# The ScalarE step that seeds the Newton refinement of the shared per-token RMSNorm factor

A Trainium2 kernel in Tile, reviewed for correctness before it was run.

## The reference

~~~python
import jax, jax.numpy as jnp
from jax import lax
import numpy as np
D_MODEL = 1024
BATCH = 1
SEQ = 512
DEPTH = 1
DEC_BATCH = 8
DEC_SEQ = 8
PAST_LEN = 4096
PAGE_SIZE = 128
D_MIX = D_MODEL
LRU_WIDTH = D_MIX // 2
LRU_HEADS = 8
LRU_HEAD_DIM = LRU_WIDTH // LRU_HEADS
LRU_C = 8.0
CONV_W = 4
POOL_WIDTH = D_MIX - LRU_WIDTH
POOL_WINDOWS = (2, 4, 8, 16)
POOL_GROUPS = len(POOL_WINDOWS)
POOL_GROUP_DIM = POOL_WIDTH // POOL_GROUPS
POOL_MAX = max(POOL_WINDOWS)
D_FF = 2816
MEM_LEN = 256
XA_HEADS = 4
XA_HEAD_DIM = D_MODEL // XA_HEADS
EPS = 1e-6
kernel_name = "hymba_rglru_pool_macaron_memxattn_step"
def rmsnorm(x, g):
    xf = x.astype(jnp.float32)
    var = jnp.mean(xf * xf, axis=-1, keepdims=True)
    return (xf * lax.rsqrt(var + EPS) * g.astype(jnp.float32)).astype(x.dtype)
def swiglu(x, w_gate, w_up, w_down):
    return (jax.nn.silu(x @ w_gate) * (x @ w_up)) @ w_down
def block_diag(u, w):
    b, t, _ = u.shape
    g, dg, _ = w.shape
    uh = u.reshape(b, t, g, dg)
    return jnp.einsum('btgi,gij->btgj', uh, w).reshape(b, t, g * dg)
def causal_conv(u, buf, w, bias):
    t = u.shape[1]
    ext = jnp.concatenate([buf, u], axis=1)
    out = bias + sum(ext[:, k:k + t] * w[k] for k in range(CONV_W))
    return out, ext[:, -(CONV_W - 1):]
def rglru(u, h0, wa, ba, wx, bx, lam):
    r = jax.nn.sigmoid(block_diag(u, wa) + ba).astype(jnp.float32)
    i = jax.nn.sigmoid(block_diag(u, wx) + bx).astype(jnp.float32)
    log_a = -LRU_C * r * jax.nn.softplus(-lam.astype(jnp.float32))
    a = jnp.exp(log_a)
    mult = jnp.sqrt(jnp.maximum(-jnp.expm1(2.0 * log_a), 0.0))
    bterm = mult * i * u.astype(jnp.float32)
    def step(h, ab):
        a_t, b_t = ab
        h = a_t * h + b_t
        return h, h
    h_last, hs = lax.scan(step, h0.astype(jnp.float32),
                          (jnp.swapaxes(a, 0, 1), jnp.swapaxes(bterm, 0, 1)))
    return jnp.swapaxes(hs, 0, 1).astype(u.dtype), h_last.astype(h0.dtype)
def pool_mixer(u, buf, pos0, w, scale):
    b, t, c = u.shape
    ext = jnp.concatenate([buf, u], axis=1)
    cs = jnp.cumsum(ext.astype(jnp.float32), axis=1)
    cs = jnp.pad(cs, ((0, 0), (1, 0), (0, 0)))
    csg = cs.reshape(b, t + POOL_MAX, POOL_GROUPS, POOL_GROUP_DIM)
    pos = pos0 + jnp.arange(t)
    pooled = []
    for g, win in enumerate(POOL_WINDOWS):
        s = csg[:, POOL_MAX:POOL_MAX + t, g] - csg[:, POOL_MAX - win:POOL_MAX - win + t, g]
        cnt = jnp.minimum(pos + 1, win).astype(jnp.float32)
        pooled.append(s / cnt[None, :, None])
    pooled = jnp.stack(pooled, axis=2).reshape(b, t, c)
    delta = (pooled - u.astype(jnp.float32)).astype(u.dtype)
    out = scale * block_diag(delta, w)
    return out, ext[:, -(POOL_MAX - 1):]
def mem_kv(mem, g, wk, wv):
    m = rmsnorm(mem, g)
    b = mem.shape[0]
    k = (m @ wk).reshape(b, MEM_LEN, XA_HEADS, XA_HEAD_DIM)
    v = (m @ wv).reshape(b, MEM_LEN, XA_HEADS, XA_HEAD_DIM)
    return k, v
def cross_attend(h, k, v, wq, wo):
    b, t, _ = h.shape
    q = (h @ wq).reshape(b, t, XA_HEADS, XA_HEAD_DIM)
    s = jnp.einsum('bthd,bmhd->bhtm', q, k).astype(jnp.float32) * (XA_HEAD_DIM ** -0.5)
    p = jax.nn.softmax(s, axis=-1).astype(v.dtype)
    o = jnp.einsum('bhtm,bmhd->bthd', p, v).reshape(b, t, D_MODEL)
    return o @ wo
def layer_forward(x, conv_buf, lru_h, pool_buf, mem_k, mem_v, pos0, p):
    x = x + 0.5 * swiglu(rmsnorm(x, p['ffn1_norm']), p['ffn1_w_gate'], p['ffn1_w_up'], p['ffn1_w_down'])
    h = rmsnorm(x, p['mix_norm'])
    proj = h @ p['w_in']
    u_lru, gate, u_pool = jnp.split(proj, [LRU_WIDTH, 2 * LRU_WIDTH], axis=-1)
    u_conv, conv_buf = causal_conv(u_lru, conv_buf, p['conv_w'], p['conv_b'])
    hs, lru_h = rglru(u_conv, lru_h, p['lru_wa'], p['lru_ba'], p['lru_wx'], p['lru_bx'], p['lru_lambda'])
    y_lru = jax.nn.gelu(gate) * hs
    y_pool, pool_buf = pool_mixer(u_pool, pool_buf, pos0, p['pool_w'], p['pool_scale'])
    x = x + jnp.concatenate([y_lru, y_pool], axis=-1) @ p['w_out']
    x = x + cross_attend(rmsnorm(x, p['xattn_norm']), mem_k, mem_v, p['xattn_wq'], p['xattn_wo'])
    x = x + 0.5 * swiglu(rmsnorm(x, p['ffn2_norm']), p['ffn2_w_gate'], p['ffn2_w_up'], p['ffn2_w_down'])
    return x, conv_buf, lru_h, pool_buf
def setup_inputs(seed: int = 0) -> dict:
    key = jax.random.key(seed)
    ks = iter(jax.random.split(key, 48))
    def nrm(shape, scale=1.0):
        return jax.random.normal(next(ks), shape, jnp.float32) * scale
    def gain(n=D_MODEL):
        return 1.0 + nrm((DEPTH, n), 0.02)
    d = D_MODEL
    a8 = jax.random.uniform(next(ks), (DEPTH, LRU_WIDTH), jnp.float32, 0.9, 0.999)
    pa = a8 ** (1.0 / LRU_C)
    lru_lambda = jnp.log(pa) - jnp.log1p(-pa)
    return {
        'x_prompt': nrm((BATCH, SEQ, d)),
        'x_sample': nrm((DEC_BATCH, DEC_SEQ, d)),
        'mem_prompt': nrm((BATCH, MEM_LEN, d)),
        'state_conv': nrm((DEPTH, DEC_BATCH, CONV_W - 1, LRU_WIDTH)),
        'state_lru': nrm((DEPTH, DEC_BATCH, LRU_WIDTH), 0.5),
        'state_pool': nrm((DEPTH, DEC_BATCH, POOL_MAX - 1, POOL_WIDTH)),
        'cache_mem_k': nrm((DEPTH, DEC_BATCH, MEM_LEN, XA_HEADS, XA_HEAD_DIM)),
        'cache_mem_v': nrm((DEPTH, DEC_BATCH, MEM_LEN, XA_HEADS, XA_HEAD_DIM)),
        'ffn1_norm': gain(),
        'ffn1_w_gate': nrm((DEPTH, d, D_FF), d ** -0.5),
        'ffn1_w_up': nrm((DEPTH, d, D_FF), d ** -0.5),
        'ffn1_w_down': nrm((DEPTH, D_FF, d), D_FF ** -0.5),
        'mix_norm': gain(),
        'w_in': nrm((DEPTH, d, 2 * LRU_WIDTH + POOL_WIDTH), d ** -0.5),
        'conv_w': nrm((DEPTH, CONV_W, LRU_WIDTH), CONV_W ** -0.5),
        'conv_b': nrm((DEPTH, LRU_WIDTH), 0.01),
        'lru_wa': nrm((DEPTH, LRU_HEADS, LRU_HEAD_DIM, LRU_HEAD_DIM), LRU_HEAD_DIM ** -0.5),
        'lru_ba': nrm((DEPTH, LRU_WIDTH), 0.01),
        'lru_wx': nrm((DEPTH, LRU_HEADS, LRU_HEAD_DIM, LRU_HEAD_DIM), LRU_HEAD_DIM ** -0.5),
        'lru_bx': nrm((DEPTH, LRU_WIDTH), 0.01),
        'lru_lambda': lru_lambda,
        'pool_w': nrm((DEPTH, POOL_GROUPS, POOL_GROUP_DIM, POOL_GROUP_DIM), POOL_GROUP_DIM ** -0.5),
        'pool_scale': gain(POOL_WIDTH),
        'w_out': nrm((DEPTH, D_MIX, d), D_MIX ** -0.5),
        'xattn_norm': gain(),
        'mem_norm': gain(),
        'xattn_wq': nrm((DEPTH, d, d), d ** -0.5),
        'xattn_wk': nrm((DEPTH, d, d), d ** -0.5),
        'xattn_wv': nrm((DEPTH, d, d), d ** -0.5),
        'xattn_wo': nrm((DEPTH, d, d), d ** -0.5),
        'ffn2_norm': gain(),
        'ffn2_w_gate': nrm((DEPTH, d, D_FF), d ** -0.5),
        'ffn2_w_up': nrm((DEPTH, d, D_FF), d ** -0.5),
        'ffn2_w_down': nrm((DEPTH, D_FF, d), D_FF ** -0.5),
        'final_norm': 1.0 + nrm((D_MODEL,), 0.02),
    }
def reference(x_prompt, x_sample, mem_prompt, state_conv, state_lru, state_pool, cache_mem_k, cache_mem_v,
              ffn1_norm, ffn1_w_gate, ffn1_w_up, ffn1_w_down,
              mix_norm, w_in, conv_w, conv_b, lru_wa, lru_ba, lru_wx, lru_bx, lru_lambda, pool_w, pool_scale, w_out,
              xattn_norm, mem_norm, xattn_wq, xattn_wk, xattn_wv, xattn_wo,
              ffn2_norm, ffn2_w_gate, ffn2_w_up, ffn2_w_down,
              final_norm):
    yp, ys = x_prompt, x_sample
    b = x_prompt.shape[0]
    zero_conv = jnp.zeros((b, CONV_W - 1, LRU_WIDTH), x_prompt.dtype)
    zero_h = jnp.zeros((b, LRU_WIDTH), state_lru.dtype)
    zero_pool = jnp.zeros((b, POOL_MAX - 1, POOL_WIDTH), x_prompt.dtype)
    p_conv, p_lru, p_pool, p_mk, p_mv = [], [], [], [], []
    s_conv, s_lru, s_pool = [], [], []
    for l in range(DEPTH):
        prm = {
            'ffn1_norm': ffn1_norm[l], 'ffn1_w_gate': ffn1_w_gate[l], 'ffn1_w_up': ffn1_w_up[l],
            'ffn1_w_down': ffn1_w_down[l], 'mix_norm': mix_norm[l], 'w_in': w_in[l],
            'conv_w': conv_w[l], 'conv_b': conv_b[l], 'lru_wa': lru_wa[l], 'lru_ba': lru_ba[l],
            'lru_wx': lru_wx[l], 'lru_bx': lru_bx[l], 'lru_lambda': lru_lambda[l],
            'pool_w': pool_w[l], 'pool_scale': pool_scale[l], 'w_out': w_out[l],
            'xattn_norm': xattn_norm[l], 'xattn_wq': xattn_wq[l], 'xattn_wo': xattn_wo[l],
            'ffn2_norm': ffn2_norm[l], 'ffn2_w_gate': ffn2_w_gate[l], 'ffn2_w_up': ffn2_w_up[l],
            'ffn2_w_down': ffn2_w_down[l],
        }
        mk, mv = mem_kv(mem_prompt, mem_norm[l], xattn_wk[l], xattn_wv[l])
        yp, pc, ph, pb = layer_forward(yp, zero_conv, zero_h, zero_pool, mk, mv, 0, prm)
        p_conv.append(pc); p_lru.append(ph); p_pool.append(pb); p_mk.append(mk); p_mv.append(mv)
        ys, sc, sh, sb = layer_forward(ys, state_conv[l], state_lru[l], state_pool[l],
                                       cache_mem_k[l], cache_mem_v[l], PAST_LEN, prm)
        s_conv.append(sc); s_lru.append(sh); s_pool.append(sb)
    y_prompt = rmsnorm(yp, final_norm)
    y_sample = rmsnorm(ys, final_norm)
    return (y_prompt, y_sample,
            jnp.stack(p_conv), jnp.stack(p_lru), jnp.stack(p_pool), jnp.stack(p_mk), jnp.stack(p_mv),
            jnp.stack(s_conv), jnp.stack(s_lru), jnp.stack(s_pool))
_drawn_inputs = setup_inputs
def setup_inputs(seed=0):
    import zlib
    import numpy as np
    out = dict(_drawn_inputs(seed))
    spreads = {}
    factors = {'ffn1_norm': 6.565,
     'lru_ba': 8.0,
     'lru_bx': 8.0,
     'pool_scale': 43.198,
     'xattn_norm': 23.922,
     'mem_norm': 7.79,
     'ffn2_norm': 26.146,
     'final_norm': 23.235}
    for name, (base, spread) in spreads.items():
        noise = np.random.default_rng([zlib.crc32(name.encode()), seed]).standard_normal(out[name].shape)
        drawn = base * np.exp(spread * noise) if base else spread * noise
        out[name] = __import__('jax').numpy.asarray(drawn.astype(out[name].dtype))
    for name, factor in factors.items():
        out[name] = (out[name] * factor).astype(out[name].dtype)
    return out
~~~

## The kernel before

This version passed the check below.

Parts that the change does not touch are left out, as marked.

~~~python
from collections import deque
from contextlib import ExitStack
import concourse.bass as bass
import concourse.tile as tile
from concourse import mybir
from concourse.masks import make_identity
from concourse._compat import with_exitstack
F32 = mybir.dt.float32
F32R = mybir.dt.float32r
AF = mybir.ActivationFunctionType
ALU = mybir.AluOpType
AX = mybir.AxisListType
PSUM = bass.MemoryType.PSUM
P = 128
DC = 8
TP, TS = 512, 64
T = TP + TS
HT = T // 2
FFC = 22
STD = (3, 2)
FAST = 4
NG = FAST + 1
PLAIN = ((18, 4),)
NQ = DC // 2
OFFS = [0, P, 2 * P, 3 * P, T - P]
TA = T - P
WARM = 7
WRB, WSB = 6, 4
KP = DC // 2
N11, N12, N21, N22, T1, T2, T3 = range(7)
T4 = N12
LC = 4
NB, ST = 8, 8
CW = 4
CS = TP + CW - 1
CE = CS + NB * (ST + CW - 1)
CN = CE - (CW - 1)
LB, PB = 12, 4
PW = 15
PS = TP + PW
PE_ = PS + NB * (ST + PW)
WINS = (2, 4, 8, 16)
ML = 256
XH, HD = 4, 256
EPS = 1e-6
NEG = {"g1": 0, "g2": 1, "gx": 0}
_C = {}
_n = 0
for _name, _w in (
    ("g1", 8), ("gm", 8), ("gx", 8), ("g2", 8), ("gf", 8), ("gk", 8),
    ("cw", 16), ("cb", 4), ("ba", 4), ("bx", 4), ("lam", 4), ("ps", 4), ("ic", 15),
):
    _C[_name] = _n
    _n += _w
NCONST = _n
NGAIN = _C["cw"]
NSTATE = LC * NB * 3 + LC * NB + LC * NB * PW
O_PC, O_SC = 0, 12
O_PL, O_SL = 108, 112
O_PP, O_SP = 144, 204
NSMALL = 684
@with_exitstack
def hybrid_step(ctx, tc, a):
    nc = tc.nc
    v, s, te = nc.vector, nc.scalar, nc.tensor
    const = ctx.enter_context(tc.tile_pool(name="const", bufs=1))
    wp = ctx.enter_context(tc.tile_pool(name="wp", bufs=WSB))
    rows = ctx.enter_context(tc.tile_pool(name="rows", bufs=2))
    now, ends = {}, {}
    def begin(name, **kw):
        cm = tc.tile_pool(name=name, reuse_waits="tile", **{"bufs": 1, **kw})
        now[name] = cm.__enter__()
        ends[name] = cm
        return now[name]
    def end(*names):
        for name in names:
            ends.pop(name).__exit__(None, None, None)
            now.pop(name)
    def f(ap):
        return ap.bitcast(F32)
    def halves(ap):
        return ap.rearrange("p (h n) -> p h n", h=2)
    banks = [0]
    def bank(name):
        banks[0] += 1
        pool, bufs = ("ps", 4) if "pr" not in now else ("ps", 3) if banks[0] % 4 else ("pr", 1)
        return now[pool].tile([P, 2, 512], F32, tag="ps", bufs=bufs, name=name)
    cst = const.tile([P, NCONST], F32, name="cst")
    nc.scalar.dma_start(cst[:, :NGAIN], a["consts"][:, :NGAIN])
    def col(name, i=0):
        c = _C[name] + i
        return cst[:, c:c + 1]
    x = const.tile([P, DC, T], F32, name="x")
    pair_ = const.tile([P, 2], F32, name="ones")
    ones, eps = pair_[:, 0:1], pair_[:, 1:2]
    v.memset(ones, 1.0 / (DC * P))
    v.memset(eps, EPS)
    ident = const.tile([P, P], F32, name="ident")
    make_identity(nc, ident)
    mean = const.tile([P, P], F32R, name="mean")
    v.tensor_scalar(mean, ident, 0.0, 1.0 / (DC * P), op0=ALU.mult, op1=ALU.add)
    neg = const.tile([P, 2, DC], F32, name="neg")
    def negate(*names):
        for name in names:
            v.tensor_scalar(neg[:, NEG[name], :], cst[:, _C[name]:_C[name] + DC], -1.0, None, op0=ALU.mult)
    negate("g1")
    def ncol(name, i=0):
        return neg[:, NEG[name], i:i + 1]
    begin("ff", space=PSUM)
    chain, latest, pinned = [None], [None], [False]
    def after_(i, j):
        tc.add_manual_dep(i.ins, j.ins.name, mybir.DependencyInfo(
            mybir.DependencyClass.NoSync, mybir.DependencyReason.DATA), reason="order")
    def mm(*args, **kw):
        i = te.matmul(*args, **kw)
        latest[0] = i.ins
        if "ff" in now or pinned[0]:
            if chain[0] is not None:
                tc.add_manual_dep(i.ins, chain[0].name, mybir.DependencyInfo(
                    mybir.DependencyClass.NoSync, mybir.DependencyReason.DATA), reason="order")
            chain[0] = i.ins
        return i
    warm = now["ff"].tile([P, 512], F32, tag="u", bufs=2, name="warm")
    for _ in range(WARM):
        mm(warm[:, :P], lhsT=ident, rhs=ident, start=True, stop=True)
    scratch = ctx.enter_context(tc.tile_pool(name="scratch", bufs=1, space=bass.MemoryType.DRAM))
    dsum = [scratch.tile([NQ, P, 2, 2 * P], F32, name=f"dsum{i}") for i in range(FAST)]
    jobs = deque()
    for i in range(FAST * NQ):
        w = a["f2_d"][i // NQ, i % NQ].rearrange("p b k n -> p b (k n)")
        jobs.append((dsum[i // NQ][i % NQ], w[:, 0:2, :], w[:, 3:4, :].to_broadcast([P, 2, 2 * P])))
    added = deque()
    def background(n=1):
        for _ in range(min(n, len(jobs) + len(added))):
            go_ = []
            if len(added) > 1 or not jobs:
                out, more = added.popleft()
                go_.append(nc.gpsimd.dma_start(out, more, accum_op=ALU.add))
            if jobs:
                out, first, more = jobs.popleft()
                go_.append(nc.gpsimd.dma_start(out, first))
                added.append((out, more))
            for i in go_:
                tc.add_manual_dep(i.ins, latest[0].name, mybir.DependencyInfo(
                    mybir.DependencyClass.Sync, mybir.DependencyReason.DATA), reason="pace")
    cast, first = [None], [None]
    def split(hi, lo, src, scale=None):
        if scale is None:
            i = cast[0] = s.copy(hi, src)
            if first[0] is not None:
                after_(i, first[0])
            return v.tensor_tensor(out=lo, in0=src, in1=f(hi), op=ALU.subtract)
        s.activation(hi, src, AF.Copy, scale=scale)
        return v.scalar_tensor_tensor(out=lo, in0=src, scalar=scale, in1=f(hi), op0=ALU.mult, op1=ALU.subtract)
    def panel(dram, n, m, name, behind=None, load_behind=None):
        raw = wp.tile([P, n, m], F32, tag="wr", bufs=WRB, name=f"wr_{name}")
        i = nc.sync.dma_start(raw, dram)
        if load_behind is not None:
            after_(i, load_behind)
        hi = wp.tile([P, n, m], F32R, tag="wh", name=f"wh_{name}")
        lo = wp.tile([P, n, m], F32R, tag="wl", name=f"wl_{name}")
        i = split(hi, lo, raw)
        if behind is not None:
            after_(i, behind)
        return hi, lo
    def mm3(out, w, xx, first, last):
        (wh, wl), (xh, xl) = w, xx
        steps = ((wh, xh), (wh, xl), (wl, xh))
        for i, (lhs, rhs) in enumerate(steps):
            for o, r in zip(out, rhs):
                mm(o, lhsT=lhs, rhs=r, start=first and i == 0, stop=last and i == 2)
    def outs(ps, n=HT):
        return [ps[:, h, :n] for h in range(2)]
    def project(ps, w, xx, order=range(DC), hs=(0, 1), first=True, last=True):
        order = list(order)
        for i, k in enumerate(order):
            mm3([ps[:, h, :HT] for h in hs], (w[0][:, k, :], w[1][:, k, :]),
                [[t[:, k, h * HT:(h + 1) * HT] for h in hs] for t in xx],
                first and i == 0, last and i == len(order) - 1)
    def operand(name, pool):
        return [pool.tile([P, DC, T], F32R, tag="A", bufs=2, name=f"{name}{i}") for i in "hl"]
    class Norm:
        def __init__(self, gain, name, pool):
            self.gain, self.name = gain, name
            self.xx = operand(name, pool)
            self.acc = rows.tile([P, T], F32, tag="acc", bufs=1, name=f"acc_{name}")
        def split(self, j):
            split(self.xx[0][:, j, :], self.xx[1][:, j, :], x[:, j, :], col(self.gain, j))
        def add(self, j):
            self.split(j)
            square_sum(self.acc, j)
        def start(self, ps):
            self.q = row_factor([self.acc], self.name, ps[:, 1, :], offs=OFFS)
        def rstd(self):
            return spread(self.q, self.name)
    def square_sum(acc, j, c0=0, c1=T):
        if j == 0:
            s.activation(acc[:, c0:c1], x[:, j, c0:c1], AF.Square)
        else:
            sq = rows.tile([P, T], F32, tag="sq", name="sq")[:, :c1 - c0]
            s.activation(sq, x[:, j, c0:c1], AF.Square)
            v.tensor_add(acc[:, c0:c1], acc[:, c0:c1], sq)
    def blocks(n, parts=2):
        h = n // parts
        return [i * h + o for i in range(parts) for o in sorted({*range(0, h - P + 1, P), h - P})]
    def row_factor(accs, name, ps, n=T, parts=2, offs=None):
        offs = offs or blocks(n, parts)
        k = len(offs)
        ps = ps[:, 512 - k:512]
        u, y, q = (rows.tile([P, 8], F32, tag=f"rf{i}", bufs=1, name=f"rf{i}_{name}")[:, :k] for i in range(3))
        for i, o in enumerate(offs):
            for j, part in enumerate(accs):
                mm(ps[:, i:i + 1], lhsT=part[:, o:o + P], rhs=ones, start=j == 0, stop=j == len(accs) - 1)
        s.activation(y, ps, AF.Sqrt, bias=eps)
        v.tensor_scalar(u, ps, EPS, None, op0=ALU.add)
        rsqrt(q, u, y)
        return q
    def rsqrt(q, u, y):
        v.reciprocal(q, y)
        v.scalar_tensor_tensor(out=y, in0=u, scalar=-0.5, in1=q, op0=ALU.mult, op1=ALU.mult)
        v.tensor_mul(y, y, q)
        return v.scalar_tensor_tensor(out=q, in0=y, scalar=1.5, in1=q, op0=ALU.add, op1=ALU.mult)
    def spread(q, name, n=T):
        h = n // 2
        pr = bank(f"rs_{name}")
        if n == T:
            moves = [(0, 0, P, 0), (1, 0, P, P), (2, 0, h - 2 * P, 2 * P), (2, h - 2 * P, 3 * P - h, h), (3, 0, P, 3 * P),
                     (4, 5 * P - T, T - 4 * P, 4 * P)]
        else:
            moves = [(i, 0, P, o) for i, o in enumerate(blocks(n))]
        for i, c0, m, o in moves:
            te.matmul(pr[:, o // h, o % h:o % h + m], lhsT=q[:, i:i + 1].to_broadcast([P, P]), rhs=ident[:, c0:c0 + m],
                      start=True, stop=True)
        r = rows.tile([P, n], F32, tag=f"rstd{n}", bufs=1, name=f"rstd_{name}")
        s.copy(halves(r), pr[:, :, :h])
        return r
    class HalfNorm(Norm):
        def __init__(self, gain, name, pool, acc=True, tiles=None):
            self.gain, self.name = gain, name
            self.xx = tiles or [[pool.tile([P, 2, 7, HT], F32R, tag="S", bufs=4, name=f"{name}{q}{i}") for i in range(2)]
                       for q in "hl"]
            self.acc = rows.tile([P, T], F32, tag="acc", bufs=1, name=f"acc_{name}") if acc else None
        def part(self, q, p, b):
            return self.xx[q][p // 2][:, p % 2, b, :]
        def split(self, j):
            b = N11 + 2 * (j % 2)
            hi, lo = (q[j // 4][:, j // 2 % 2, b:b + 2, :] for q in self.xx)
            if j or self.acc is not None:
                return split(hi, lo, halves(x[:, j, :]), ncol(self.gain, j))
            else:
                for h in range(2):
                    split(hi[:, h, :], lo[:, h, :], x[:, j, h * HT:(h + 1) * HT], ncol(self.gain, j))
        def sums(self, p, t, behind=None):
            hi, lo = (q[p // 2][:, p % 2] for q in self.xx)
            c1, c2 = 2 * p, 2 * p + 1
            x11, x12 = (x[:, c1, h * HT:(h + 1) * HT] for h in range(2))
            x22 = x[:, c2, HT:]
            b = halves(rows.tile([P, T], F32, tag="sq", name=f"b_{self.name}{p}"))
            b12, b22 = b[:, 0, :], b[:, 1, :]
            t1, t2, t3 = (t[:, i, :] for i in range(3))
            s.activation(b12, x12, AF.Copy, scale=col(self.gain, c1))
            s.activation(b22, x22, AF.Copy, scale=col(self.gain, c2))
            i = v.scalar_tensor_tensor(out=t1, in0=x11, scalar=ncol(self.gain, c1), in1=b12, op0=ALU.mult, op1=ALU.add)
            if behind is not None:
                after_(i, behind)
            v.tensor_sub(t2, b22, t1)
            v.tensor_sub(t3, b12, b22)
            split(hi[:, T1:T3 + 1, :], lo[:, T1:T3 + 1, :], t)
        def last(self, i, t):
            self.last_sum(i, t)
            self.last_split(i, t)
        def last_split(self, i, t):
            hi, lo = (q[i] for q in self.xx)
            split(hi[:, :, T4, :], lo[:, :, T4, :], t)
        def last_sum(self, i, t):
            hi, lo = (q[i] for q in self.xx)
            for k in range(2):
                c2 = 4 * i + 2 * k + 1
                v.scalar_tensor_tensor(out=t[:, k, :], in0=x[:, c2, :HT], scalar=col(self.gain, c2),
                                       in1=f(hi[:, k, T2, :]), op0=ALU.mult, op1=ALU.subtract)
            v.tensor_sub(t, t, f(lo[:, :, T2, :]))
    def product(out, w, n, b, start):
        for k in range(KP):
            for i, (qw, qx) in enumerate(((0, 0), (0, 1), (1, 0))):
                mm(out, lhsT=w(qw, k), rhs=n.part(qx, k, b), start=start and k == 0 and i == 0,
                   stop=k == KP - 1 and i == 2, skip_group_check=True)
    def ffn(name, n, fp, turn, plain, head=False):
        wstd, wgu, wq, wd, wq2 = (a[f"{name}_{q}"] for q in ("s", "gu", "d", "dp", "d2"))
        def single(tag, nm_):
            return now["ff"].tile([P, 512], F32, tag=tag, bufs={"u": 2, "d": 4}.get(tag, 1), name=nm_)
        def small_tile(nm_):
            return fp.tile([P, HT], F32, tag="pc", bufs=2, name=nm_)
        def full_tile(nm_):
            return fp.tile([P, T], F32, tag="e", bufs=3, name=nm_)
        def raw_tile(nm_):
            return wp.tile([P, 2, KP, P], F32, tag="wr", bufs=WRB, name=nm_)
        def std(ps, w, ks):
            for k in ks:
                mm3(ps, (w[0][:, k, :], w[1][:, k, :]),
                    [[n.part(q, k // 2, N11 + 2 * (k % 2) + h) for h in range(2)] for q in range(2)],
                    k == 0, k == DC - 1)
        def accumulators(i):
            if (plain - i) % 2:
                return [[single("d", f"{q}{h}") for h in range(2)] for q in ("pg", "pu")]
            return [single("u", f"pg{h}") for h in range(2)], [single(tag, f"pu{tag}") for tag in "ca"]
        def pieces(ps, sb):
            return [(q[:, :HT], sb[:, h * HT:(h + 1) * HT]) for h, q in enumerate(ps)]
        def cols(ps):
            return [q[:, :HT] for q in ps]
        def std_out(i, pg, pu):
            e = full_tile("e")
            for (p, q), (_, rr) in zip(pieces(pg, e), pieces(pg, r)):
                v.tensor_mul(q, p, rr)
            s.activation(e, e, AF.Silu, scale=-1.0)
            v.tensor_mul(e, e, r)
            for p, q in pieces(pu, e):
                out = v.scalar_tensor_tensor(out=q, in0=p, scalar=-1.0, in1=q, op0=ALU.mult, op1=ALU.mult)
            raw[i] = e
            return out
        raws, W = {}, {}
        out_ = [None]
        def parts_of(src, nm_):
            w = [wp.tile([P, 2, KP, P], F32R, tag=tag, name=f"{tag}_{nm_}") for tag in ("wh", "wl")]
            split(*w, src)
            if out_[0] is not None and nm_ == "e":
                after_(cast[0], out_[0])
            return [lambda q, k, i=i: w[q][:, i, k, :] for i in range(2)]
        def load_11(f, behind=None):
            if f < FFC:
                raws[f] = [raw_tile("r0")]
                i = nc.sync.dma_start(raws[f][0], wgu[f - plain, :, 0:2])
                if behind is not None:
                    after_(i, behind)
        def load_12(f, behind=None):
            if f < FFC:
                raws[f].append(raw_tile("r1"))
                i = nc.sync.dma_start(raws[f][1][:, 0], wgu[f - plain, :, 2])
                if behind is not None:
                    after_(i, behind)
        def sum_eh(f):
            if f < FFC:
                r0, r1 = raws[f]
                i = v.tensor_add(r1[:, 1], r0[:, 0], r0[:, 1])
                if head and f < plain + 2:
                    after_(i, plain_done if f > plain else row_done)
                nc.gpsimd.dma_start(r0[:, 0], wgu[f - plain, :, 3], accum_op=ALU.add)
        def load_22(f):
            if f < FFC:
                raw22[f] = wp.tile([P, KP, P], F32, tag="wr", bufs=WRB, name="r22")
                nc.sync.dma_start(raw22[f], wgu[f - plain, :, 3])
        def prepare_e(f):
            if f < FFC:
                W[f] = {}
                W[f]["E"], W[f]["11"] = parts_of(raws[f][0], "e")
        def prepare_g(f):
            if f < FFC:
                r0, r1 = raws[f]
                v.tensor_add(r0[:, 1], r0[:, 1], r0[:, 0])
                v.tensor_add(r0[:, 0], r0[:, 1], r1[:, 0])
                W[f]["G"], W[f]["F"] = parts_of(r0, "g")
        def prepare_h(f):
            if f < FFC:
                W[f]["12"], W[f]["H"] = parts_of(raws.pop(f)[1], "h")
        def prepare_22(f):
            w = [wp.tile([P, KP, P], F32R, tag=tag, name=f"{tag}_22") for tag in ("wh", "wl")]
            split(*w, raw22.pop(f))
            W[f]["22"] = lambda q, k: w[q][:, k, :]
        steps = deque()
        panels = [(gi, j) for gi in range(len(PLAIN)) for j in range(DC)]
        fetched, wdown, wdone = {}, {}, [None]
        def fetch(i):
            if i < len(panels) and i not in fetched:
                gi, j = panels[i]
                c0, fg = PLAIN[gi]
                c0 -= PLAIN[0][0]
                fetched[i] = wp.tile([P, fg, P], F32, tag="wr", bufs=WRB, name=f"wr_d{j}")
                nc.sync.dma_start(fetched[i], wd[j, :, c0:c0 + fg, :])
        def make(i, into=None):
            if i < len(panels) and i not in wdown:
                fetch(i)
                gi, j = panels[i]
                w = into
                if w is None:
                    w = [fp.tile([P, PLAIN[gi][1], P], F32R, tag=tag, bufs=3, name=f"{tag}{j}") for tag in ("dh", "dl")]
                wdone[0] = split(*w, fetched[i])
                wdown[i] = w
        def down(gi, after=None):
            c0, fg = PLAIN[gi]
            pd = {}
            def step(j, k):
                i = gi * DC + j
                if k == 0:
                    make(i)
                    make(i + 1)
                    fetch(i + 2)
                    pd[j] = [single("d", f"pd{h}") for h in range(2)]
                mm3(cols(pd[j]), [q[:, k, :] for q in wdown[i]],
                    [[q[:, h * HT:(h + 1) * HT] for h in range(2)] for q in hidden(c0 + k)], k == 0, k == fg - 1)
                if k == fg - 1 and after:
                    for p, q in pieces(pd[j], x[:, j, :]):
                        v.scalar_tensor_tensor(out=q, in0=p, scalar=0.5, in1=q, op0=ALU.mult, op1=ALU.add)
                    after(j)
                elif k == fg - 1:
                    add = rows.tile([P, T], F32, tag="sq", name="add")
                    for p, q in pieces(pd[j], add):
                        s.activation(q, p, AF.Copy, scale=0.5)
                    nc.gpsimd.dma_start(x[:, j, :], add, accum_op=ALU.add)
            steps.extend((step, j, k) for j in range(DC) for k in range(fg))
        def go(m):
            for _ in range(min(m, len(steps))):
                some = steps.popleft()
                for q, *at in some if isinstance(some, list) else [some]:
                    q(*at)
        def hidden(f):
# ... lines 415 to 417 left out
        def pair(p):
            pairs[p] = [fp.tile([P, 7, HT], F32R, tag=tag, bufs=3, name=f"{tag}{p}") for tag in ("ph", "pl")]
# ... lines 420 to 442 left out
        td = fp.tile([P, 4, 2, P], F32, name="td")
# ... lines 444 to 448 left out
        def fetch_pair(i, half):
            if i < NG * NQ:
# ... lines 451 to 458 left out
                if half == 0:
                    t = draw[i] = fp.tile([P, 2, P], F32, tag="t2", bufs=2, name=f"t2{i}")[:, :depth(i)]
                    nc.sync.dma_start(t, wq2[q, :, 3] if g == FAST else wq[g, q, :, 3 * head])
        def ensure(n):
            while made[0] < min(n, 4 * NG * NQ):
                i, k = divmod(made[0], 4)
                d, half = depth(i), i % 2 * (i >= FAST * NQ)
                w = [fp.tile([P, 2, 2, P], F32R, tag=tag, bufs=3, name=f"{tag}{i}{k}")[:, :, :d] for tag in ("dh", "dl")]
# ... lines 467 to 495 left out
        def quick(g):
# ... lines 497 to 503 left out
            def spare(i, nm_):
                if not head or i <= FAST * NQ:
                    return rows.tile([P, T], F32, tag="sq", name=nm_)
                return wp.tile([P, DC * P], F32, tag="wr", bufs=WRB, name=nm_)[:, :T]
            def take(dst, src, sign):
                taken[0] = s.activation(dst, src, AF.Copy, scale=0.5 * sign)
            def s11(i):
                ensure(4 * i + 2)
                ps[i] = cols([single("d", q) for q in ("dU", "dC", "dA", "dD")])
                U, C, A, D = ps[i]
                put(i, "11", N11, U, True)
                s.copy(A, U)
            def sE(i):
                U, C, A, D = ps[i]
                put(i, "E", T1, C, True)
                t = halves(rows.tile([P, T], F32, tag="acc", bufs=1, name="add_e"))
# ... lines 520 to 523 left out
            def sF(i):
                ensure(4 * i + 3)
                U, C, A, D = ps[i]
                put(i, "F", T2, U, False)
                s.copy(D, U)
            def s12(i):
                U, C, A, D = ps[i]
# ... lines 531 to 533 left out
            def sH(i):
                ensure(4 * i + 4)
                U, C, A, D = ps[i]
# ... lines 537 to 539 left out
            def sG(i):
                ensure(4 * i + 5)
                U, C, A, D = ps[i]
# ... lines 543 to 546 left out
            def s22(i):
                U, C, A, D = ps[i]
# ... lines 549 to 557 left out
        if head:
            xs = [fp.tile([P, DC * P], F32, tag=tag, bufs=3, name=f"xs_{tag}{i}") for i in range(2) for tag in ("ph", "pl")]
        ts = [fp.tile([P, 2, 3, HT], F32, tag=tag, bufs=3, name=f"t_{tag}") for tag in ("ph", "pl")]
        ps0, ps1 = accumulators(0), accumulators(1)
        if head:
            ws = [[wp.tile([P, DC, P], dt, tag=tag, bufs=bufs, name=f"{tag}_0{i}")
# ... lines 564 to 574 left out
            s.activation(rows.tile([P, T], F32, tag="acc", bufs=1, name="table")[:, :1], ones, AF.Sqrt)
# ... lines 576 to 608 left out
        if head:
            u, y, q = (rows.tile([P, 8], F32, tag=f"rf{i}", bufs=1, name=f"rf{i}_{n.name}")[:, :5] for i in range(3))
            ms = rows.tile([P, T], F32, tag="acc", bufs=1, name=f"ms_{n.name}")[:, :5]
# ... lines 612 to 614 left out
            for i in range(5):
# ... lines 616 to 618 left out
                s.activation(t, t, AF.Square, accum_out=ms[:m, i:i + 1])
            first[0] = s.activation(y, ms, AF.Sqrt, scale=1.0 / (DC * P), bias=eps)
            v.tensor_scalar(u, ms, 1.0 / (DC * P), EPS, op0=ALU.mult, op1=ALU.add)
            row_done = rsqrt(q, u, y)
# ... lines 623 to 641 left out
        r = rows.tile([P, T], F32, tag=f"rstd{T}", bufs=1, name=f"rstd_{n.name}")
# ... lines 643 to 690 left out
        for f in range(plain, FFC):
            w = W[f]
            U, C, A = (single(tag, f"p{tag}")[:, :HT] for tag in "uca")
# ... lines 694 to 779 left out
        big = [tp.tile([P, fg, DC, P], F32R, name=f"t{q}") for q in "hl"]
        gfr = tp.tile([P, DC * P], F32, name="gfr")
        nc.sync.dma_start(gfr, a["gf_row"])
        twice = tp.tile([P, P], F32, name="twice")
# ... lines 784 to 787 left out
        i = s.activation(rows.tile([P, T], F32, tag="acc", bufs=1, name="table")[:, :1], ones, AF.Sqrt)
        after_(i, cast[0])
        ws = [wdown[gi * DC + j] for j in range(DC)]
        acc = rows.tile([P, T], F32, tag="acc", bufs=1, name="acc_f")
        pds = {}
        for j in range(DC):
# ... lines 794 to 807 left out
            else:
                sq = rows.tile([P, T], F32, tag="sq", name="sq")[:, :TA]
# ... lines 810 to 831 left out
        m = tp.tile([P, 8], F32, name="mb")
        m0, m1, m2, b0, b1, ub, power, qb = (m[:, i:i + 1] for i in range(8))
        g.memset(power, -0.5)
        sq = [rows.tile([P, T], F32, tag="sq", name=f"sq_b{h}") for h in range(2)]
        y0 = tp.tile([P, 768], F32, name="y0")
        ob = tp.tile([P, DC * P], F32, name="ob")
# ... lines 838 to 889 left out
    if True:
        small = mp.tile([P, NSMALL], F32, name="small")
        yy = operand("y", now["r2"])
        st = mp.tile([P, NSTATE], F32, name="st")
# ... lines 894 to 897 left out
        gwh = mp.tile([P, 3 * LC, P], F32R, name="gwh")
        gwl = mp.tile([P, 3 * LC, P], F32R, name="gwl")
        for c0, c1 in ((0, 2 * LC), (2 * LC, 3 * LC)):
            gw = wp.tile([P, c1 - c0, P], F32, tag="wr", bufs=WRB, name="gw")
            nc.sync.dma_start(gw, a["gw"][:, c0:c1, :])
            split(gwh[:, c0:c1, :], gwl[:, c0:c1, :], gw)
        def tiny(name):
            return mp.tile([P, LC], F32, name=name)
# ... lines 906 to 937 left out
        def ltemp(name, dt=F32, **kw):
            return mp.tile([P, CN], dt, tag="l", bufs=LB, name=name, **kw)
        def ptemp(n, name, dt=F32):
            return mp.tile([P, n], dt, tag="p", bufs=PB, name=name)
# ... lines 942 to 949 left out
        def lru_in(c):
            u = mp.tile([P, CE], F32, tag="u", bufs=2, name=f"u{c}")
# ... lines 952 to 957 left out
        def lru_conv(c):
            u = us[c]
            uc = ltemp(f"uc{c}")
            s.activation(uc, u[:, 0:CN], AF.Identity, scale=col("cw", c), bias=col("cb", c))
            for k in range(1, CW):
                v.scalar_tensor_tensor(out=uc, in0=u[:, k:k + CN], scalar=col("cw", k * LC + c), in1=uc,
# ... lines 964 to 967 left out
        CH = CN // 2
        def lru_gates(c):
            uc, *ux = ucs[c]
            ri[c] = []
            for k, bias in ((0, "ba"), (LC, "bx")):
                pg = bank(f"pg{c}_{k}")
                mm3(outs(pg, CH), (gwh[:, k + c, :], gwl[:, k + c, :]),
                    [[q[:, h * CH:(h + 1) * CH] for h in range(2)] for q in ux], True, True)
                g = ltemp(f"ri{k}_{c}")
                s.activation(halves(g), pg[:, :, :CH], AF.Sigmoid, bias=col(bias, c))
                ri[c].append(g)
            v.tensor_mul(ri[c][1], ri[c][1], uc)
        def lru_scan(cs):
            for c in cs:
                aa = ltemp(f"aa{c}")
                m = mp.tile([P, CN], F32, tag="u", bufs=2, name=f"m{c}")
# ... lines 984 to 991 left out
            for c in cs:
                m, h = ri[c]
                roots.append(s.activation(m, m, AF.Sqrt))
                v.tensor_mul(m, m, h)
                v.tensor_copy(seqs(m, TP, ST + CW - 1, CW - 2, 1), st_lru[:, c, :].unsqueeze(2))
# ... lines 997 to 1008 left out
        def pool_delta(c):
# ... lines 1010 to 1017 left out
            d = rows.tile([P, T], F32, tag="sq", name=f"pd{c}")
# ... lines 1019 to 1023 left out
            t = mp.tile([P, PW], F32, tag="pt", name=f"pt{c}")
# ... lines 1025 to 1083 left out
    spare = [now["r1"].tile([P, DC * T], F32R, tag="A", bufs=2, name=f"nx{i}0") for i in "hl"]
    nx = HalfNorm("gx", "nx", None, tiles=[
        [q[:, :14 * HT].rearrange("p (a b n) -> p a b n", a=2, b=7),
         xl.tile([P, 4096], F32R, tag="S", bufs=2, name=f"nx{i}1")[:, :14 * HT].rearrange(
             "p (a b n) -> p a b n", a=2, b=7)] for i, q in zip("hl", spare)])
    if True:
        def xtemp(n, name):
            return rows.tile([P, T], F32, tag="sq", name=name)[:, :n]
        raw_ = xp.tile([P, 4 * ML * KP], F32, tag="kk", name="mem")
        mem = [raw_[:, i * ML:(i + 1) * ML] for i in range(DC)]
        nc.sync.dma_start(raw_[:, :DC * ML].rearrange("p (c n) -> p c n", c=DC), a["memT"])
        mss = xp.tile([P, 2], F32, name="mss")
        def mem_rows():
            for i in range(2):
                q = wp.tile([P, DC * P], F32, tag="wr", bufs=WRB, name=f"mr{i}")
                nc.sync.dma_start(q, a["mem_r"][i])
                s.activation(q, q, AF.Square, accum_out=mss[:, i:i + 1])
        def mem_factor():
            u, y, q = (rows.tile([P, 8], F32, tag=f"rf{i}", bufs=1, name=f"rf{i}_mem")[:, :2] for i in range(3))
            s.activation(y, mss, AF.Sqrt, bias=eps, scale=1.0 / (DC * P))
            v.tensor_scalar(u, mss, 1.0 / (DC * P), EPS, op0=ALU.mult, op1=ALU.add)
            rsqrt(q, u, y)
            return q
        mh, ml = (xp.tile([P, DC, ML], F32R, name=f"m{q}") for q in "hl")
# ... lines 1108 to 1134 left out
        late = now["r2"].tile([P, DC * T], F32, tag="A", bufs=2, name="t_nx")
        nx.sums(KP - 1, sums_in(late, 0))
        kk = xp.tile([P, 2, DC, ML], F32R, tag="kk", name="kk")
# ... lines 1138 to 1149 left out
        def load_keys(j, tags=("wr", "wr")):
            cks[j] = [wp.tile([P, 4, ML], F32, tag=tag, bufs=WRB if tag == "wr" else WSB, name=f"ck{g}{j}")
# ... lines 1152 to 1161 left out
        def load_q(p):
            if p < KP:
                raws[p] = [wp.tile([P, 2, KP, P], F32, tag="wr", bufs=WRB, name=f"q{i}_{p}") for i in "01"]
                for i, t in enumerate(raws[p]):
                    nc.sync.dma_start(t, a["wqs"][p, :, 2 * i:2 * i + 2])
        def prepare_q(p, what):
# ... lines 1168 to 1181 left out
            w = [wp.tile([P, len(names), KP, P], F32R, tag=tag, name=f"{tag}_q{names[0]}") for tag in ("wh", "wl")]
# ... lines 1183 to 1185 left out
        def query(p):
            w, z = W[p], zz[p % 2]
            U, B, C, A = (now["pq"].tile([P, 512], F32, tag="q", bufs=6, name=f"q{tag}{p}")[:, :HT] for tag in "ubca")
# ... lines 1189 to 1243 left out
        pr_, nr, rs = (xp.tile([P, n], F32, name=q) for q, n in (("pr", 4), ("nr", 4), ("rs", TS)))
# ... lines 1245 to 1262 left out
        sps = now["pr"].tile([P, 2, 512], F32, tag="ps", bufs=1, name="ss")
        begin("pq", space=PSUM)
        qq = []
        zz = [rows.tile([P, T], F32, tag=tag, bufs=1, name=f"z_{tag}")[:, :2 * NB * 4 * ST].rearrange(
# ... lines 1267 to 1276 left out
        vv = now["r1"].tile([P, 2, 2, XH * HD], F32R, tag="A", bufs=2, name="vv")
# ... lines 1278 to 1293 left out
        def softmax(pt, ps, n, name, r=None):
            mx = xp.tile([P, 4], F32, tag="mx", bufs=2, name=f"mx{name}")
            sm = xp.tile([P, 4], F32, tag="sm", bufs=2, name=f"sm{name}")
# ... lines 1297 to 1301 left out
            for i in range(n):
                s.activation(pt[:, i, :], ps[:, i, :], AF.Exp, bias=mx[:, i:i + 1],
                             scale=HD ** -0.5 if r is None else r[:, i:i + 1], accum_out=sm[:, i:i + 1])
            v.reciprocal(sm[:, :n], sm[:, :n])
# ... lines 1306 to 1318 left out
        def prompt_turn(h):
# ... lines 1320 to 1324 left out
            pp = xl.tile([P, 2, 2, TP], F32R, tag="S", bufs=2, name=f"pp{h}")
# ... lines 1326 to 1344 left out
        def sample_values(b):
            g, q = divmod(b, 4)
            ps = bank(f"sv{b}")
            for m in range(2):
                t = wp.tile([P, XH * HD], F32, tag=("wh", "wl")[m], name=f"cv{b}{m}")
# ... lines 1350 to 1375 left out
        at = now["r1"].tile([P, DC * T], F32, tag="A", bufs=2, name="at")
# ... lines 1377 to 1416 left out
        for j in range(DC):
# ... lines 1418 to 1427 left out
            if j % 2:
                n2.sums(j // 2, now["r1"].tile([P, 3, HT], F32, tag="A", bufs=2, name=f"t_n2{j}"))
# ... lines 1430 to 1437 left out
_OUTS = {
# ... lines 1439 to 1519 left out
def kernel(**inputs):
# ... lines 1521 to 1525 left out
    a = {k: nc.dram_tensor(k, q.shape, mybir.dt.from_np(q.dtype), kind="ExternalInput").ap()
         for k, q in arrays.items()}
    for k, shape in _OUTS.items():
        a[k] = nc.dram_tensor(k, shape, F32, kind="ExternalOutput").ap()
# ... lines 1530 to 1534 left out
~~~

## The change

`row_factor` turns per-token sums of squares into the RMSNorm scale. One-column matmuls put each token's mean square in PSUM, ScalarE makes a first estimate from it, and `rsqrt` refines that estimate with a Newton step on VectorE. The change makes the ScalarE estimate with the reciprocal-square-root table function, using the same `eps` bias and the same tiles. The refinement is kept to remove the table's approximation error.

~~~diff
--- before.py
+++ after.py
@@ -210,9 +210,9 @@
         u, y, q = (rows.tile([P, 8], F32, tag=f"rf{i}", bufs=1, name=f"rf{i}_{name}")[:, :k] for i in range(3))
         for i, o in enumerate(offs):
             for j, part in enumerate(accs):
                 mm(ps[:, i:i + 1], lhsT=part[:, o:o + P], rhs=ones, start=j == 0, stop=j == len(accs) - 1)
-        s.activation(y, ps, AF.Sqrt, bias=eps)
+        s.activation(y, ps, AF.Abs_reciprocal_sqrt, bias=eps)
         v.tensor_scalar(u, ps, EPS, None, op0=ALU.add)
         rsqrt(q, u, y)
         return q
     def rsqrt(q, u, y):
~~~

## The check

The check is the build for the chip, then a run in the instruction-level simulator with its race detector on. The run must end, and the outputs must be finite and agree with the reference within bounds. The ways it can end:

A. it passes
B. a data race: two accesses to the same memory (SBUF, PSUM or DRAM) that nothing orders, a PSUM bank conflict among them
C. a semaphore race: a wait that different increments can meet, or an increment or clear that is not ordered with a wait and can change what the wait sees
D. deadlock or hang: instructions wait on each other for ever, whether the build finds the cycle, the simulator stops, or the run times out
E. NaN or inf turns up in an output or on the way
F. wrong values: finite, but they differ from the reference by more than the check allows
G. a read of memory that was never written or still holds another tile's data, or an access out of bounds
H. the build refuses the kernel: no space, an operand or instruction that the hardware rules do not allow, or a check of the builder such as low-precision accumulation
I. the chip stops the program with an error

## The review, before the run

**Values in `row_factor` and `rsqrt` (least trusted).** The old `y` was sqrt(ms + eps). `rsqrt` begins with `v.reciprocal(q, y)`, which made the seed q0 = u^-0.5. The new `y` is already u^-0.5, and the helper still inverts it, so q0 = u^0.5.

The Newton lines then give y = -0.5·u·q0² = -0.5·u², and q = (1.5 - 0.5·u²)·sqrt(u). At u = 1 this equals the right answer, and the error there is only second order: for u = 1 + d it is about 1.5·d². The change would therefore survive only on tokens whose mean square is close to 1.

**What u is at the first use.** The first FFN takes its factor from its own code (`first[0] = s.activation(y, ms, AF.Sqrt, ...)`), which is unchanged. `mem_factor` also keeps `AF.Sqrt`. `Norm.start` calls `row_factor`, and the mix norm is the first norm after the first FFN.

The `ffn1_norm` gain is 6.565, so gate and up each have a standard deviation of about 6.6. silu(gate)·up then has a variance near 20.5 · 43 ≈ 880. The 0.5 factor brings the residual's mean square to about 220.

- The right factor is 0.067.
- The computed factor is about (1.5 - 24200)·14.8 ≈ -3.6e5.
- The ratio is near -5e6, with the wrong sign. It is still finite.

**What follows.** The projections come out near 5e6. The sigmoids saturate and the scan stays finite. `y_lru` is gelu(gate)·hs, a product of two such values, near 1e13. After `w_out`, x is about 1e13 and its mean square about 1e26, which still fits fp32.

The cross-attention norm is `HalfNorm("gx", "nx", ...)`. It has an `acc` and reaches `row_factor` again. There q0 is about 1e13, and -0.5·u² is about -5e51, which overflows to -inf in `v.tensor_mul(y, y, q)` at the latest. The last Newton line makes q = -inf.

If `spread` multiplies that q by `ident` in a matmul, -inf·0 gives NaN in every column of the block. Using q directly as the softmax scale gives inf - inf, also NaN. The attention result is added into x, so NaN reaches `y_prompt` and `y_sample`.

**ScalarE function and tables.** The name must exist in the enum, and both builder and simulator must accept it. Nothing shown settles this. The Trainium skill, "ScalarE: Activation LUTs", warns about the accuracy of `Rsqrt` and `Reciprocal`, and a builder refusal of a related function is the main alternative. Another table set may be needed. The build inserts loads itself, so the dummy `AF.Sqrt` preloads named "table" cost time, not correctness. The activation functions visible in the kernel do not suggest more than eight sets.

**Domain.** The input is a mean of squares plus `eps = 1e-6`, so it is positive. No division by zero occurs at the activation.

**PSUM.** The columns `ps[:, 512 - k:512]` are written by the same one-column matmuls with the same start and stop flags. ScalarE and VectorE both read them as before, and Tile orders these accesses. Safe.

**Slots.** `u, y, q` keep tags `rf0` to `rf2` with `bufs=1`, and the first writer of each is unchanged. No slot wait is added. Safe.

**Uninitialised reads.** All 128 rows of each column are written: `OFFS` ends at `T - P`, so each block holds 128 tokens. Safe.

**Shapes and dtypes.** The operands are still fp32 [128, k], with a [128, 1] bias. Safe.

**Semaphores and ordering.** The instruction has the same operands and the same place in program order. The `after_` edges are untouched, since `first[0]` and `cast[0]` do not refer to this activation. No race and no deadlock is added.

Chances: A 2%, B 1%, C 0%, D 1%, E 63%, F 14%, G 1%, H 17%, I 1%.

Forecast: E.

## The result

The version produced NaN or inf.

~~~text
NonfiniteError: rf1_nx_6916 has 573 nonfinite elements, 89.53125%
~~~

## Why

`row_factor` gives `rsqrt` a value of a different meaning than `rsqrt` expects. `rsqrt(q, u, y)` opens with `v.reciprocal(q, y)`, so `y` must be sqrt(u), where u is the mean square plus `EPS`. The changed line, `s.activation(y, ps, AF.Abs_reciprocal_sqrt, bias=eps)`, already delivers u^-0.5. The reciprocal turns that back, and the Newton step starts from q0 = u^0.5.

The next lines write `y` twice:

- `v.scalar_tensor_tensor(out=y, in0=u, scalar=-0.5, in1=q, ...)` gives -0.5·u^1.5.
- `v.tensor_mul(y, y, q)` gives -0.5·u², where the intended value is close to -0.5 for every u.

The last line then gives q = (1.5 - 0.5·u²)·u^0.5. This is right at u = 1, nearly right close to it, and far off well away from it.

The tile in the message fits. The name `rf1` with suffix `nx` is `y`, the second tile of the tuple in `row_factor`, for `HalfNorm("gx", "nx", ...)`. `OFFS` has five entries, so the slice is 128 · 5 = 640 elements, and 573 / 640 is 89.53125%.

With fp32's limit near 3.4e38, the product -0.5·u² overflows once u passes about 2.6e19. The first product overflows once u passes about 7.7e25.

Ordinary activations do not reach such a u, so the residual must have been damaged earlier. The source that fits is the mix norm, taking its factor through the same helper. With a mean square near 220 (an estimate), its factor is about 0.5·u³ ≈ 5e6 times too large and negative. That error passes through `w_in`, and `y_lru` multiplies two such values. The residual's mean square can then come near 1e26. It stays finite until the cross-attention norm squares it in `rsqrt`.

The ratio grows as u³, so the later mean square grows roughly as the twelfth power of u. A modest spread between tokens could therefore leave 67 entries finite at the first product, whose limit of 7.7e25 lies close to that estimate; the second product's limit lies far below it. The last two blocks also overlap by 64 tokens, so these are entries and not distinct tokens.

The smallest repair is to put `AF.Sqrt` back on that line. The version before the change has this line and passed. It cures the cause, because `rsqrt` again receives a square root.

Another repair keeps the new function: `row_factor` writes its result into `q` and runs only the three Newton lines (not run). The reciprocal must stay for `mem_factor` and the first FFN, which still pass square roots to `rsqrt`. The PSUM columns, tile tags, `OFFS` and ordering edges have nothing to do with the fault. A clamp on `y` would leave the wrong seed in place.

The evidence does not settle which of the two writes of `y` overflowed, nor the actual mean squares. The call that starts the mix norm is left out, so its part is inferred from the size of the values. The table's accuracy was not tested.

## On a chip

Yes, by the code's arithmetic: every norm that uses `row_factor` would get a wrong factor wherever the mean square is away from 1, and the same fp32 products would leave the range, since the Trainium skill's page "VectorE: DVE Perf Modes" gives the engine FP32 compute. No chip run is shown, and nothing shown states how this activation function behaves on the chip.

## The review in hindsight

The review was right in cause, letter and place. The deciding step was to read the callee after the changed line: "The new `y` is already u^-0.5, and the helper still inverts it, so q0 = u^0.5." It then carried real magnitudes from the scaled `ffn1_norm` gain forward, which separated wrong finite values at the mix norm from overflow at the cross-attention norm. The message names a tile of that second norm, and the tile is the one the review expected to overflow.

One real looseness is that it used a single typical mean square, near 1e26, for all tokens. That predicts overflow in every entry, while 67 of 640 stayed finite. Carrying its own 0.5·u³ growth over a spread of tokens, and comparing with the first product's limit, could have warned of this.

The later steps, from "`spread` multiplies that q by `ident`" to NaN in `y_prompt`, were not reached, because the run stopped at `y`. The run also answers its main alternative: the kernel got past the build and into execution with this function.

## What to carry to other kernels

When a change swaps the function that produces an intermediate, read the first line of every consumer and check that it still expects that quantity: here a square root became a reciprocal root in front of `v.reciprocal`. A Newton step does not repair a seed of the wrong meaning; put a value well away from 1 through it, because at u = 1 the inverted seed looks correct. Then follow the size of the error through later products and squares, since the first non-finite value may appear one norm after the first wrong one.
